# A change to a kernel

A Trainium2 kernel in Tile. Each change is traced through the code before it is run; then its result is given, and at the end why.

## The inputs

From the reference program:

~~~python
D_MODEL = 2048
BATCH = 1
SEQ = 256
DEPTH = 2
N_MIXERS = 2
N_RET_LAYERS = (DEPTH + 1) // 2
N_POOL_LAYERS = DEPTH // 2
EPS = 1e-6
N_RET_HEADS = 8
RET_QK_DIM = D_MODEL
RET_V_DIM = 2 * D_MODEL
RET_HEAD_QK = RET_QK_DIM // N_RET_HEADS
RET_HEAD_V = RET_V_DIM // N_RET_HEADS
RET_GATE_DIM = RET_V_DIM
RET_IN_COLS = 2 * RET_QK_DIM + RET_V_DIM + RET_GATE_DIM
RET_CHUNK = 128
ROPE_BASE = 10000.0
POOL_WIDTH = 2 * D_MODEL
POOL_WINDOWS = (2, 4, 8, 16)
POOL_GROUPS = len(POOL_WINDOWS)
POOL_GROUP_DIM = POOL_WIDTH // POOL_GROUPS
kernel_name = "hybrid_retention_pooling_gated"
_drawn_inputs = setup_inputs
def setup_inputs(seed: int = 0) -> dict:
    key = jax.random.key(seed)
    ks = jax.random.split(key, 13)
    f32 = jnp.float32
    nr, npl = N_RET_LAYERS, N_POOL_LAYERS
    return {
        "x": jax.random.normal(ks[0], (BATCH, SEQ, D_MODEL), f32),
        "ret_norm": 1.0 + 0.05 * jax.random.normal(ks[1], (nr, D_MODEL), f32),
        "ret_w_in": jax.random.normal(ks[2], (nr, D_MODEL, RET_IN_COLS), f32) * D_MODEL ** -0.5,
        "ret_gn": 1.0 + 0.05 * jax.random.normal(ks[3], (nr, RET_V_DIM), f32),
        "ret_w_out": jax.random.normal(ks[4], (nr, RET_V_DIM, D_MODEL), f32) * RET_V_DIM ** -0.5,
        "pool_norm": 1.0 + 0.05 * jax.random.normal(ks[5], (npl, D_MODEL), f32),
        "pool_w_in": jax.random.normal(ks[6], (npl, D_MODEL, 2 * POOL_WIDTH), f32) * D_MODEL ** -0.5,
        "pool_w_grp": jax.random.normal(ks[7], (npl, POOL_GROUPS, POOL_GROUP_DIM, POOL_GROUP_DIM), f32) * POOL_GROUP_DIM ** -0.5,
        "pool_b_grp": 0.01 * jax.random.normal(ks[8], (npl, POOL_GROUPS, POOL_GROUP_DIM), f32),
        "pool_scale": 1.0 + 0.1 * jax.random.normal(ks[9], (npl, POOL_WIDTH), f32),
        "pool_w_out": jax.random.normal(ks[10], (npl, POOL_WIDTH, D_MODEL), f32) * POOL_WIDTH ** -0.5,
        "final_norm": 1.0 + 0.05 * jax.random.normal(ks[11], (D_MODEL,), f32),
    }
def setup_inputs(seed=0):
    import zlib
    import numpy as np
    out = dict(_drawn_inputs(seed))
    spreads = {}
    factors = {'pool_b_grp': 8.0}
    for name, (base, spread) in spreads.items():
        noise = np.random.default_rng([zlib.crc32(name.encode()), seed]).standard_normal(out[name].shape)
        drawn = base * np.exp(spread * noise) if base else spread * noise
        out[name] = __import__('jax').numpy.asarray(drawn.astype(out[name].dtype))
    for name, factor in factors.items():
        out[name] = (out[name] * factor).astype(out[name].dtype)
    return out
~~~

## The kernel

This version passes the check below.

~~~python
from contextlib import ExitStack
import concourse.bass as bass
import concourse.tile as tile
from concourse import mybir
from concourse._compat import with_exitstack
F32 = mybir.dt.float32
F32R = mybir.dt.float32r
I32 = mybir.dt.int32
AF = mybir.ActivationFunctionType
ALU = mybir.AluOpType
P = 128
D = 2048
S = 256
KT = D // P
NH = 8
DV = 512
VT = 2 * D // P
WINDOWS = (2, 4, 8, 16)
NG = len(WINDOWS)
GT = VT // NG
PAD = 8
EPS = 1e-6
UNIT = 2048
HALF = UNIT // 2
@with_exitstack
def kernel_body(
    ctx: ExitStack,
    tc: tile.TileContext,
    xT: bass.AP,
    ret_in: bass.AP,
    ret_out: bass.AP,
    pool_in: bass.AP,
    pool_grp: bass.AP,
    pool_out: bass.AP,
    vecs: bass.AP,
    g_last: bass.AP,
    rope: bass.AP,
    masks: bass.AP,
    icnt: bass.AP,
    ident: bass.AP,
    out: bass.AP,
):
    nc = tc.nc
    const = ctx.enter_context(tc.tile_pool(name="const", bufs=1))
    wpool = ctx.enter_context(tc.tile_pool(name="wpool", bufs=3))
    act = ctx.enter_context(tc.tile_pool(name="act", bufs=1))
    ev = ctx.enter_context(tc.tile_pool(name="ev", bufs=2))
    ps_acc = ctx.enter_context(tc.tile_pool(name="ps_acc", bufs=4, space=bass.MemoryType.PSUM))
    ps_ret = ctx.enter_context(tc.tile_pool(name="ps_ret", bufs=4, space=bass.MemoryType.PSUM))
    def split(hi, lo, src):
        nc.scalar.copy(hi, src)
        nc.vector.tensor_tensor(out=lo, in0=src, in1=hi.bitcast(F32), op=ALU.subtract)
    def split_scaled(hi, lo, src, scale):
        nc.scalar.activation(hi, src, AF.Identity, scale=scale)
        nc.vector.scalar_tensor_tensor(
            out=lo, in0=src, scalar=scale, in1=hi.bitcast(F32), op0=ALU.mult, op1=ALU.subtract
        )
    def weights(src, own=None):
        raw = wpool.tile([P, UNIT], F32, tag="raw", name="raw", bufs=2)
        nc.sync.dma_start(out=raw, in_=src)
        halves = []
        for i in range(2):
            if own is None:
                hi = wpool.tile([P, HALF], F32R, tag="whi", name="whi")
                lo = wpool.tile([P, HALF], F32R, tag="wlo", name="wlo")
            else:
                hi, lo = own[:, i, 0], own[:, i, 1]
            split(hi, lo, raw[:, i * HALF : (i + 1) * HALF])
            halves.append((hi, lo))
        return halves
    def stationary(acc, blocks, moving):
        n = len(blocks)
        for k, (hi, lo) in enumerate(blocks):
            nc.tensor.matmul(acc, hi, moving[:, k], start=(k == 0), stop=False)
            nc.tensor.matmul(acc[:, :S], lo, moving[:, k, 0], start=False, stop=(k == n - 1))
    def blocks_of(halves, n=8):
        return [(hi[:, j * P : (j + 1) * P], lo[:, j * P : (j + 1) * P]) for hi, lo in halves for j in range(n)]
    def joined(dst, acc):
        t = ev.tile([P, S], F32, tag="hl", name="hl", bufs=3)
        nc.scalar.copy(t, acc[:, S:])
        nc.vector.tensor_tensor(out=dst, in0=acc[:, :S], in1=t, op=ALU.add)
    def column_sums(sums):
        sp = ev.tile([P, 2, S], F32R, tag="sp", name="sp", bufs=1)
        split(sp[:, 0], sp[:, 1], sums)
        tot = ps_ret.tile([P, 512], F32, tag="ret", name="tot")
        nc.tensor.matmul(tot[:, :S], ones, sp[:, 0], start=True, stop=False)
        nc.tensor.matmul(tot[:, :S], ones, sp[:, 1], start=False, stop=True)
        return tot[:, :S]
    def rsqrt(dst, a):
        n = a.shape[-1]
        t = ev.tile([P, n], F32, tag=f"rs_t{n}", name="rs_t", bufs=1)
        nc.vector.tensor_scalar(
            out=t.bitcast(I32), in0=a.bitcast(I32), scalar1=1, scalar2=None, op0=ALU.logical_shift_right
        )
        nc.vector.tensor_scalar(
            out=dst.bitcast(I32), in0=t.bitcast(I32), scalar1=-1.0, scalar2=float(0x5F3759DF),
            op0=ALU.mult, op1=ALU.add,
        )
        if n == 1:
            nc.vector.tensor_scalar(out=a, in0=a, scalar1=-0.5, scalar2=None, op0=ALU.mult)
        for _ in range(3):
            if n == 1:
                nc.vector.tensor_scalar(out=t, in0=dst, scalar1=dst, scalar2=a, op0=ALU.mult, op1=ALU.mult)
                nc.vector.tensor_scalar(out=dst, in0=t, scalar1=1.5, scalar2=dst, op0=ALU.add, op1=ALU.mult)
                continue
            nc.vector.tensor_tensor(out=t, in0=dst, in1=dst, op=ALU.mult)
            nc.vector.scalar_tensor_tensor(out=t, in0=t, scalar=-0.5, in1=a, op0=ALU.mult, op1=ALU.mult)
            nc.vector.scalar_tensor_tensor(out=dst, in0=t, scalar=1.5, in1=dst, op0=ALU.add, op1=ALU.mult)
    def rms(dst, src, scale):
        a = ev.tile([P, S], F32, tag="rs_a", name="rs_a", bufs=1)
        nc.vector.tensor_scalar(out=a, in0=src, scalar1=scale, scalar2=EPS, op0=ALU.mult, op1=ALU.add)
        rsqrt(dst, a)
    def wide(ap, n):
        return ap[:, None, :].broadcast_to([P, n, S])
    vec = const.tile([P, 128], F32, name="vec")
    nc.sync.dma_start(out=vec, in_=vecs)
    g_ret, g_pool = vec[:, 0:16], vec[:, 16:32]
    gn, b_grp, scl = vec[:, 32:64], vec[:, 64:96], vec[:, 96:128]
    ones_f = const.tile([P, P], F32, name="ones_f")
    nc.gpsimd.memset(ones_f, 1.0)
    ones = const.tile([P, P], F32R, name="ones")
    nc.scalar.copy(ones, ones_f)
    cold = ps_ret.tile([P, 512], F32, tag="ret", name="cold")
    for _ in range(9):
        nc.tensor.matmul(cold[:, :P], ones_f, ones_f, start=True, stop=True)
    hs = act.tile([P, KT, 2, S], F32R, tag="hs", name="hs")
    with tc.tile_pool(name="rt", bufs=1) as rt:
        xin = act.tile([P, KT * S + 4 * UNIT], F32, tag="os", name="xin")
        raw4 = xin[:, KT * S :].rearrange("p (u f) -> p u f", u=4)
        xin = xin[:, : KT * S].rearrange("p (k s) -> p k s", s=S)
        qk = rt.tile([P, 4, S], F32, tag="qk", name="qk")
        accs = [ps_acc.tile([P, 512], F32, tag="acc", name="acc") for _ in range(4)]
        ssq2 = rt.tile([P, 2, S], F32, tag="tcos", name="ssq2")
        for u in range(4):
            raw = raw4[:, u]
            pieces = ((0, 1), (1, 1), (2, 2)) if u == 0 else ((0, 2), (2, 2))
            for i, n in pieces:
                k = 4 * u + i
                ws = slice(i * 512, (i + n) * 512)
                nc.sync.dma_start(out=xin[:, k : k + n], in_=xT[:, k : k + n])
                nc.sync.dma_start(out=raw[:, ws], in_=ret_in[u][:, ws])
            for i in range(2):
                hi = wpool.tile([P, HALF], F32R, tag="whi", name="whi")
                lo = wpool.tile([P, HALF], F32R, tag="wlo", name="wlo")
                for j in range(2):
                    k = 4 * u + 2 * i + j
                    split_scaled(hs[:, k, 0], hs[:, k, 1], xin[:, k], g_ret[:, k : k + 1])
                    if u == 0 and i == 0:
                        ws = slice(j * 512, (j + 1) * 512)
                        split(hi[:, ws], lo[:, ws], raw[:, ws])
                if u or i:
                    split(hi, lo, raw[:, i * HALF : (i + 1) * HALF])
                for j in range(2):
                    k = 4 * u + 2 * i + j
                    for c in range(4):
                        b = slice((4 * j + c) * P, (4 * j + c + 1) * P)
                        nc.tensor.matmul(accs[c], hi[:, b], hs[:, k], start=(k == 0), stop=False)
                        nc.tensor.matmul(accs[c][:, :S], lo[:, b], hs[:, k, 0], start=False, stop=(k == KT - 1))
                k = 4 * u + 2 * i
                if k == 0:
                    nc.gpsimd.tensor_tensor(out=ssq2, in0=xin[:, k : k + 2], in1=xin[:, k : k + 2], op=ALU.mult)
                else:
                    sq = rt.tile([P, 2, S], F32, tag="osq", name="sq", bufs=2)
                    nc.gpsimd.tensor_tensor(out=sq, in0=xin[:, k : k + 2], in1=xin[:, k : k + 2], op=ALU.mult)
                    nc.gpsimd.tensor_tensor(out=ssq2, in0=ssq2, in1=sq, op=ALU.add)
        idt = const.tile([P, P], F32, name="idt")
        tc.keep_in_program_order(nc.gpsimd.dma_start(out=idt, in_=ident))
        rp = rt.tile([P, 2, S], F32, name="rp")
        tc.keep_in_program_order(nc.gpsimd.dma_start(out=rp, in_=rope))
        ssq = ev.tile([P, S], F32, tag="ssq", name="ssq", bufs=1)
        nc.gpsimd.tensor_tensor(out=ssq, in0=ssq2[:, 0], in1=ssq2[:, 1], op=ALU.add)
        for c in range(4):
            joined(qk[:, c], accs[c])
        rs = rt.tile([P, S], F32, name="rs")
        rms(rs, column_sums(ssq), 1.0 / D)
        rpr = rt.tile([P, 2, S], F32, name="rpr")
        nc.vector.tensor_tensor(out=rpr, in0=rp, in1=wide(rs, 2), op=ALU.mult)
        rst = ps_ret.tile([P, 512], F32, tag="ret", name="rst")
        rsn = rt.tile([P, 2], F32, name="rsn")
        for t in range(2):
            nc.tensor.transpose(rst[:, t * P : (t + 1) * P], rs[:, t * P : (t + 1) * P], idt)
            nc.vector.tensor_copy(rsn[:, t : t + 1], rst[:, t * P : t * P + 1])
        os = act.tile([P, VT, 2, S], F32R, tag="os", name="os")
        unit = 4
        for h in range(NH):
            if h:
                qk = rt.tile([P, 4, S], F32, tag="qk", name="qk")
            for c in range(4 if h else 0):
                blocks = blocks_of(weights(ret_in[unit]))
                unit += 1
                acc = ps_acc.tile([P, 512], F32, tag="acc", name="acc")
                stationary(acc, blocks, hs)
                joined(qk[:, c], acc)
            qs = rt.tile([P, 4, 2, S], F32R, tag="qs", name="qs")
            tcos = rt.tile([P, 2, 2, S], F32, tag="tcos", name="tcos")
            tsin = rt.tile([P, 2, 2, S], F32, tag="tsin", name="tsin")
            nc.vector.tensor_tensor(out=tcos.rearrange("p a b s -> p (a b) s"), in0=qk, in1=wide(rpr[:, 0], 4), op=ALU.mult)
            nc.vector.tensor_tensor(out=tsin.rearrange("p a b s -> p (a b) s"), in0=qk, in1=wide(rpr[:, 1], 4), op=ALU.mult)
            qr = qk.rearrange("p (a b) s -> p a b s", a=2)
            nc.vector.tensor_tensor(out=qr[:, :, 0], in0=tcos[:, :, 0], in1=tsin[:, :, 1], op=ALU.subtract)
            nc.vector.tensor_tensor(out=qr[:, :, 1], in0=tsin[:, :, 0], in1=tcos[:, :, 1], op=ALU.add)
            split(qs[:, :, 0], qs[:, :, 1], qk)
            mk = rt.tile([P, 2, S], F32, tag="mk", name="mk", bufs=2)
            tc.keep_in_program_order(nc.gpsimd.dma_start(out=mk, in_=masks[h]))
            sc = ps_ret.tile([P, 2, S], F32, tag="ret", name="sc")
            for j in range(2):
                n = 0
                for a in range(2):
                    for p, q in ((0, 0), (0, 1), (1, 0)):
                        nc.tensor.matmul(
                            sc[:, j], qs[:, 2 + a, p, j * P : (j + 1) * P], qs[:, a, q],
                            start=(n == 0), stop=(n == 5),
                        )
                        n += 1
            sm = rt.tile([P, 2, S], F32, tag="sm", name="sm")
            nc.vector.tensor_tensor(out=sm, in0=sc, in1=mk, op=ALU.mult)
            ss = rt.tile([P, 2, 2, S], F32R, tag="ss", name="ss")
            split(ss[:, 0], ss[:, 1], sm)
            accv = [ps_acc.tile([P, 512], F32, tag="acc", name="accv") for _ in range(2)]
            for c in range(4):
                halves = weights(ret_in[unit])
                unit += 1
                for i, (hi, lo) in enumerate(halves):
                    for j in range(2):
                        k = 4 * c + 2 * i + j
                        for t in range(2):
                            ts = slice(t * P, (t + 1) * P)
                            ws = slice(j * 512, (j + 1) * 512)
                            nc.tensor.matmul(accv[t], hs[:, k, 0, ts], hi[:, ws], start=(k == 0), stop=False)
                            nc.tensor.matmul(accv[t], hs[:, k, 1, ts], hi[:, ws], start=False, stop=False)
                            nc.tensor.matmul(accv[t], hs[:, k, 0, ts], lo[:, ws], start=False, stop=(k == KT - 1))
            vs = rt.tile([P, 2, 2, DV], F32R, tag="vs", name="vs")
            for t in range(2):
                vt = rt.tile([P, DV], F32, tag="vt", name="vt", bufs=2)
                vm = rt.tile([P, 1], F32, tag="vm", name="vm", bufs=2)
                nc.scalar.activation(vt, accv[t], AF.Identity, scale=rsn[:, t : t + 1], accum_out=vm)
                nc.vector.tensor_scalar(out=vm, in0=vm, scalar1=-1.0 / DV, scalar2=None, op0=ALU.mult)
                nc.scalar.activation(vs[:, t, 0], vt, AF.Identity, bias=vm)
                nc.vector.scalar_tensor_tensor(
                    out=vs[:, t, 1], in0=vt, scalar=vm, in1=vs[:, t, 0].bitcast(F32), op0=ALU.add, op1=ALU.subtract
                )
            po = [ps_ret.tile([P, 2, S], F32, tag="ret", name="po") for _ in range(2)]
            sqs = []
            for b in range(2):
                for e in range(2):
                    cs = slice((2 * b + e) * P, (2 * b + e + 1) * P)
                    n = 0
                    for j in range(2):
                        for p, q in ((0, 0), (0, 1), (1, 0)):
                            nc.tensor.matmul(po[b][:, e], vs[:, j, p, cs], ss[:, q, j], start=(n == 0), stop=(n == 5))
                            n += 1
                sq = rt.tile([P, 2, S], F32, tag="osq", name="osq", bufs=2)
                nc.scalar.activation(sq, po[b], AF.Square)
                sqs.append(sq)
            nc.vector.tensor_tensor(out=sqs[0], in0=sqs[0], in1=sqs[1], op=ALU.add)
            nc.vector.tensor_tensor(out=sqs[0][:, 0], in0=sqs[0][:, 0], in1=sqs[0][:, 1], op=ALU.add)
            ors = rt.tile([P, S], F32, tag="ors", name="ors")
            rms(ors, column_sums(sqs[0][:, 0]), 1.0 / DV)
            gz = rt.tile([P, 4, S], F32, tag="gz", name="gz")
            for c in range(4):
                blocks = blocks_of(weights(ret_in[unit]))
                unit += 1
                acc = ps_acc.tile([P, 512], F32, tag="acc", name="acc")
                stationary(acc, blocks, hs)
                joined(gz[:, c], acc)
                nc.vector.tensor_tensor(out=gz[:, c], in0=gz[:, c], in1=rs, op=ALU.mult)
                nc.scalar.activation(gz[:, c], gz[:, c], AF.Silu)
            nc.vector.tensor_tensor(out=gz, in0=gz, in1=wide(ors, 4), op=ALU.mult)
            for c in range(4):
                e = 4 * h + c
                nc.vector.scalar_tensor_tensor(
                    out=gz[:, c], in0=po[c // 2][:, c % 2], scalar=gn[:, e : e + 1], in1=gz[:, c],
                    op0=ALU.mult, op1=ALU.mult,
                )
            split(os[:, 4 * h : 4 * h + 4, 0], os[:, 4 * h : 4 * h + 4, 1], gz)
    with tc.tile_pool(name="pl", bufs=1) as pl:
        xh = pl.tile([P, KT, S], F32, name="xh")
        ic = pl.tile([P, NG, S], F32, name="ic")
        hs2 = act.tile([P, KT, 2, S], F32R, tag="hs", name="hs2")
        ssq = ev.tile([P, S], F32, tag="ssq", name="ssq2", bufs=1)
        for n in range(KT):
            if n % 2 == 0:
                tc.keep_in_program_order(nc.gpsimd.dma_start(out=xh[:, n : n + 2], in_=xT[:, n : n + 2]))
            blocks = blocks_of(weights(ret_out[2 * n])) + blocks_of(weights(ret_out[2 * n + 1]))
            acc = ps_acc.tile([P, 512], F32, tag="acc", name="acc")
            stationary(acc, blocks, os)
            t = ev.tile([P, S], F32, tag="yo", name="yo")
            joined(t, acc)
            nc.vector.tensor_tensor(out=xh[:, n], in0=xh[:, n], in1=t, op=ALU.add)
            split_scaled(hs2[:, n, 0], hs2[:, n, 1], xh[:, n], g_pool[:, n : n + 1])
            if n == 0:
                nc.gpsimd.tensor_tensor(out=ssq, in0=xh[:, n], in1=xh[:, n], op=ALU.mult)
            else:
                sq = ev.tile([P, S], F32, tag="sq", name="sq")
                nc.gpsimd.tensor_tensor(out=sq, in0=xh[:, n], in1=xh[:, n], op=ALU.mult)
                nc.gpsimd.tensor_tensor(out=ssq, in0=ssq, in1=sq, op=ALU.add)
        rs = pl.tile([P, S], F32, name="rs2")
        rms(rs, column_sums(ssq), 1.0 / D)
        tc.keep_in_program_order(nc.gpsimd.dma_start(out=ic, in_=icnt))
        gs = act.tile([P, VT, 2, S], F32R, tag="os", name="gs")
        ubuf = []
        for i in range(4):
            u = pl.tile([P, PAD + S], F32, name=f"u{i}")
            nc.vector.memset(u[:, :PAD], 0.0)
            ubuf.append(u)
        wbuf = []
        for i in range(4):
            w = pl.tile([P, PAD + S], F32, name=f"w{i}")
            nc.vector.memset(w[:, :PAD], 0.0)
            wbuf.append(w)
        for g, win in enumerate(WINDOWS):
            ms = pl.tile([P, GT, 2, S], F32R, tag="ms", name="ms")
            for c in range(GT):
                blocks = blocks_of(weights(pool_in[2 * GT * g + c]))
                acc = ps_acc.tile([P, 512], F32, tag="acc", name="acc")
                stationary(acc, blocks, hs2)
                u = ubuf[c % 4]
                joined(u[:, PAD:], acc)
                nc.vector.tensor_tensor(out=u[:, PAD:], in0=u[:, PAD:], in1=rs, op=ALU.mult)
                src, step, b = u, 1, 0
                while step < win:
                    dst = wbuf[2 * (c % 2) + b]
                    nc.vector.tensor_tensor(
                        out=dst[:, PAD:], in0=src[:, PAD:], in1=src[:, PAD - step : PAD - step + S], op=ALU.add
                    )
                    src, step, b = dst, 2 * step, 1 - b
                mx = pl.tile([P, S], F32, tag="mx", name="mx", bufs=2)
                nc.vector.tensor_tensor(out=mx, in0=src[:, PAD:], in1=ic[:, g], op=ALU.mult)
                nc.vector.tensor_tensor(out=mx, in0=mx, in1=u[:, PAD:], op=ALU.subtract)
                split(ms[:, c, 0], ms[:, c, 1], mx)
            gz = pl.tile([P, GT, S], F32, tag="gz", name="gz2")
            for c in range(GT):
                blocks = blocks_of(weights(pool_in[2 * GT * g + GT + c]))
                acc = ps_acc.tile([P, 512], F32, tag="acc", name="acc")
                stationary(acc, blocks, hs2)
                joined(gz[:, c], acc)
                nc.vector.tensor_tensor(out=gz[:, c], in0=gz[:, c], in1=rs, op=ALU.mult)
                nc.scalar.activation(gz[:, c], gz[:, c], AF.Silu)
            for c in range(GT // 2):
                halves = weights(pool_grp[GT // 2 * g + c])
                for i in range(2):
                    e = GT * g + 2 * c + i
                    acc = ps_acc.tile([P, 512], F32, tag="acc", name="acc")
                    stationary(acc, blocks_of(halves[i : i + 1]), ms)
                    t = ev.tile([P, S], F32, tag="hl", name="hl", bufs=3)
                    nc.scalar.copy(t, acc[:, S:])
                    m = pl.tile([P, S], F32, tag="m", name="m", bufs=2)
                    nc.vector.scalar_tensor_tensor(
                        out=m, in0=acc[:, :S], scalar=b_grp[:, e : e + 1], in1=t, op0=ALU.add, op1=ALU.add
                    )
                    nc.vector.scalar_tensor_tensor(
                        out=m, in0=m, scalar=scl[:, e : e + 1], in1=gz[:, 2 * c + i], op0=ALU.mult, op1=ALU.mult
                    )
                    split(gs[:, e, 0], gs[:, e, 1], m)
        last = act.tile([P, 3, D], F32, tag="hs", name="last")
        xn, gb = last[:, :2], last[:, 2]
        tc.keep_in_program_order(nc.gpsimd.dma_start(out=gb, in_=g_last))
        for t in range(2):
            for c in range(4):
                turned = ps_ret.tile([P, 512], F32, tag="ret", name="turned")
                for j in range(4):
                    nc.tensor.transpose(turned[:, j * P : (j + 1) * P], xh[:, 4 * c + j, t * P : (t + 1) * P], idt)
                nc.scalar.copy(xn[:, t, c * 512 : (c + 1) * 512], turned)
        own = pl.tile([P, 2, 2, HALF], F32R, tag="ms", name="own")
        part = pl.tile([P, 2, 4], F32, name="part")
        base = pl.tile([P, 2], F32, name="base")
        for c in range(4):
            cs = slice(c * 512, (c + 1) * 512)
            accy = [ps_acc.tile([P, 512], F32, tag="acc", name="accy") for _ in range(2)]
            def rows(half, t):
                ts = slice(t * P, (t + 1) * P)
                hi, lo = halves[half]
                for j in range(2):
                    k = 2 * half + j
                    ws = slice(j * 512, (j + 1) * 512)
                    nc.tensor.matmul(accy[t], gs[:, k, 0, ts], hi[:, ws], start=(k == 0), stop=False)
                    nc.tensor.matmul(accy[t], gs[:, k, 1, ts], hi[:, ws], start=False, stop=False)
                    nc.tensor.matmul(accy[t], gs[:, k, 0, ts], lo[:, ws], start=False, stop=(k == VT - 1))
            halves = []
            for u in range(8):
                halves += weights(pool_out[8 * c + u], own if (c, u) == (3, 7) else None)
                if c < 3 or u < 6:
                    for half in (2 * u, 2 * u + 1):
                        rows(half, 0)
                        rows(half, 1)
            if c == 3:
                with tc.manual_schedule(engines={mybir.EngineType.PE}):
                    for t in range(2):
                        for half in range(12, 16):
                            rows(half, t)
            for t in range(2):
                y = xn[:, t, cs]
                nc.vector.tensor_tensor(out=y, in0=y, in1=accy[t], op=ALU.add)
                sq = pl.tile([P, 512], F32, tag="gz", name="sqn", bufs=1)
                nc.scalar.activation(sq, y, AF.Square, accum_out=part[:, t, c : c + 1])
                if c == 2:
                    nc.vector.tensor_reduce(out=base[:, t : t + 1], in_=part[:, t, :3], op=ALU.add, axis=mybir.AxisListType.X)
                    nc.vector.tensor_scalar(
                        out=base[:, t : t + 1], in0=base[:, t : t + 1], scalar1=1.0 / D, scalar2=EPS,
                        op0=ALU.mult, op1=ALU.add,
                    )
                nc.gpsimd.tensor_tensor(out=y, in0=y, in1=gb[:, cs], op=ALU.mult)
                if c == 3:
                    a = ev.tile([P, 1], F32, tag="rs_a1", name="rs_a", bufs=2)
                    r = ev.tile([P, 1], F32, tag="rs_r1", name="rs_r", bufs=2)
                    nc.vector.tensor_scalar(
                        out=a, in0=part[:, t, c : c + 1], scalar1=1.0 / D, scalar2=base[:, t : t + 1],
                        op0=ALU.mult, op1=ALU.add,
                    )
                    rsqrt(r, a)
                    for q in range(4):
                        ps = slice(q * 512, (q + 1) * 512)
                        piece = xn[:, t, ps]
                        if q == 1 or (q > 1 and t == 0):
                            nc.scalar.activation(piece, piece, AF.Identity, scale=r)
                        else:
                            eng = nc.gpsimd if t == 0 else nc.vector
                            eng.tensor_scalar(out=piece, in0=piece, scalar1=r, scalar2=None, op0=ALU.mult)
                        nc.sync.dma_start(out=out[t][:, ps], in_=piece)
def _layout(inputs):
    import numpy as np
    f = np.float32
    def units(w):
        k, n = w.shape
        w = w.reshape(k // P, P, n // P, P).transpose(2, 1, 0, 3).reshape(n // P, P, k)
        if k == 2 * UNIT:
            w = w.reshape(n // P, P, 2, UNIT).transpose(0, 2, 1, 3)
        elif 2 * k == UNIT:
            w = w.reshape(n // P // 2, 2, P, k).transpose(0, 2, 1, 3)
        return np.ascontiguousarray(w).reshape(-1, P, UNIT)
    def row_units(w):
        w = w.reshape(-1, 4, P, w.shape[1] // DV, DV).transpose(3, 0, 2, 1, 4)
        return np.ascontiguousarray(w).reshape(-1, P, UNIT)
    def by_partition(v):
        return v.reshape(-1, P).T
    w = inputs["ret_w_in"][0]
    q = units(w[:, :D]).reshape(NH, 2, P, UNIT)
    k = units(w[:, D : 2 * D]).reshape(NH, 2, P, UNIT)
    v = row_units(w[:, 2 * D : 4 * D]).reshape(NH, 4, P, UNIT)
    z = units(w[:, 4 * D :]).reshape(NH, 4, P, UNIT)
    ret_in = np.concatenate([q, k, v, z], axis=1).reshape(-1, P, UNIT)
    first = ret_in[:4].reshape(4, P, 4, 4, P).transpose(2, 1, 3, 0, 4).reshape(4, P, UNIT)
    ret_in = np.concatenate([first, ret_in[4:]])
    w = inputs["pool_w_in"][0]
    u = units(w[:, : 2 * D]).reshape(NG, GT, P, UNIT)
    z = units(w[:, 2 * D :]).reshape(NG, GT, P, UNIT)
    pool_in = np.concatenate([u, z], axis=1).reshape(-1, P, UNIT)
    pool_grp = np.concatenate([units(m) for m in inputs["pool_w_grp"][0]])
    vecs = np.concatenate(
        [
            by_partition(inputs["ret_norm"][0]),
            by_partition(inputs["pool_norm"][0]),
            by_partition(inputs["ret_gn"][0]),
            by_partition(inputs["pool_b_grp"][0]),
            by_partition(inputs["pool_scale"][0]),
        ],
        axis=1,
    )
    half = np.arange(P, dtype=f)
    inv = f(10000.0) ** (-half / f(P))
    ang = np.arange(S, dtype=f)[None, :] * inv[:, None]
    rope = np.stack([np.cos(ang), np.sin(ang)], axis=1)
    lg = np.log1p(-np.exp2(f(-5.0) - np.arange(NH, dtype=f)))
    diff = (np.arange(S)[None, None, :] - np.arange(S).reshape(2, P, 1)).astype(f)
    m = np.where(diff[None] >= 0, np.exp(np.maximum(diff, f(0.0))[None] * lg[:, None, None, None]), f(0.0))
    masks = (m * f(1.0 / 16.0)).transpose(0, 2, 1, 3)
    t = np.arange(S)
    icnt = np.stack([f(1.0) / np.minimum(t + 1, w).astype(f) for w in WINDOWS])
    icnt = np.broadcast_to(icnt[None], (P, NG, S))
    return {
        "xT": inputs["x"][0].T.reshape(KT, P, S).transpose(1, 0, 2),
        "ret_in": ret_in,
        "ret_out": units(inputs["ret_w_out"][0]),
        "pool_in": pool_in,
        "pool_grp": pool_grp,
        "pool_out": row_units(inputs["pool_w_out"][0]),
        "vecs": vecs,
        "g_last": np.broadcast_to(inputs["final_norm"], (P, D)),
        "rope": rope,
        "masks": masks,
        "icnt": icnt,
        "ident": np.eye(P, dtype=f),
    }
def kernel(**inputs):
    import numpy as np
    import concourse.bacc as bacc
    from concourse.bass_utils import run_bass_kernel_spmd
    nc = bacc.Bacc("TRN2", target_bir_lowering=False, num_devices=1)
    arrays, args = {}, []
    for name, a in _layout({n: np.asarray(a) for n, a in inputs.items()}).items():
        a = np.ascontiguousarray(a)
        arrays[f"in_{name}"] = a
        args.append(nc.dram_tensor(f"in_{name}", a.shape, mybir.dt.from_np(a.dtype), kind="ExternalInput").ap())
    args.append(nc.dram_tensor("out", (2, P, D), F32, kind="ExternalOutput").ap())
    with tile.TileContext(nc, schedule_with_timeline_sim=True) as tc:
        kernel_body(tc, *args)
    r = run_bass_kernel_spmd(nc, [arrays], core_ids=[0])
    return r.results[0]["out"].reshape(1, S, D)
~~~

## The check

Each version is built for the chip and then run in the instruction-level simulator with its race detector on. The run must end, and the outputs must be finite and agree with the reference within bounds. A version can fail by a data race, a semaphore race, a deadlock, NaN or inf, wrong values, a read of memory that it has not written, or a refusal by the build. The simulator fills memory that was never written with NaN and refuses most reads of bytes that still belong to an earlier tile. Tile gives a tile its slot at its first write; tiles of one tag take their slots in the order in which the code first writes them, while other ready work may be reordered; a deadlock over slots is found when the kernel is built. The race detector takes semaphore waits and drains, with what follows from them, as order. Queue order serves between TensorE's matmuls and transposes, except in the row-tile case below; on another engine it does not order a compute instruction's write after an earlier compute instruction's read, whatever the distance. It also counts as data races, when nothing orders them, two engines on one PSUM bank and 32-partition quadrant, reads included; two matmuls from different row tiles of one tiling mode into one bank and quadrant; and two Pool instructions in which different Q7 cores both read or both write the same 16 partitions, the cores being counted from each operand's start partition. A wait on an engine's compute instruction covers its earlier compute instructions. Most reads of SBUF or PSUM bytes last written under another tensor's name are refused, padding included.

## Change 1, to the kernel above

~~~diff
--- before.py
+++ after.py
@@ -45,8 +45,8 @@
     wpool = ctx.enter_context(tc.tile_pool(name="wpool", bufs=3))
     act = ctx.enter_context(tc.tile_pool(name="act", bufs=1))
     ev = ctx.enter_context(tc.tile_pool(name="ev", bufs=2))
-    ps_acc = ctx.enter_context(tc.tile_pool(name="ps_acc", bufs=4, space=bass.MemoryType.PSUM))
-    ps_ret = ctx.enter_context(tc.tile_pool(name="ps_ret", bufs=4, space=bass.MemoryType.PSUM))
+    ps_acc = ctx.enter_context(tc.tile_pool(name="ps_acc", bufs=3, space=bass.MemoryType.PSUM))
+    ps_ret = ctx.enter_context(tc.tile_pool(name="ps_ret", bufs=5, space=bass.MemoryType.PSUM))
     def split(hi, lo, src):
         nc.scalar.copy(hi, src)
         nc.vector.tensor_tensor(out=lo, in0=src, in1=hi.bitcast(F32), op=ALU.subtract)
@@ -56,7 +56,7 @@
             out=lo, in0=src, scalar=scale, in1=hi.bitcast(F32), op0=ALU.mult, op1=ALU.subtract
         )
     def weights(src, own=None):
-        raw = wpool.tile([P, UNIT], F32, tag="raw", name="raw", bufs=2)
+        raw = wpool.tile([P, UNIT], F32, tag="raw", name="raw", bufs=3)
         nc.sync.dma_start(out=raw, in_=src)
         halves = []
         for i in range(2):
@@ -76,7 +76,7 @@
     def blocks_of(halves, n=8):
         return [(hi[:, j * P : (j + 1) * P], lo[:, j * P : (j + 1) * P]) for hi, lo in halves for j in range(n)]
     def joined(dst, acc):
-        t = ev.tile([P, S], F32, tag="hl", name="hl", bufs=3)
+        t = ev.tile([P, S], F32, tag="hl", name="hl", bufs=2)
         nc.scalar.copy(t, acc[:, S:])
         nc.vector.tensor_tensor(out=dst, in0=acc[:, :S], in1=t, op=ALU.add)
     def column_sums(sums):
@@ -129,7 +129,8 @@
         raw4 = xin[:, KT * S :].rearrange("p (u f) -> p u f", u=4)
         xin = xin[:, : KT * S].rearrange("p (k s) -> p k s", s=S)
         qk = rt.tile([P, 4, S], F32, tag="qk", name="qk")
-        accs = [ps_acc.tile([P, 512], F32, tag="acc", name="acc") for _ in range(4)]
+        accs = [ps_acc.tile([P, 512], F32, tag="acc", name="acc") for _ in range(3)]
+        accs.append(ps_ret.tile([P, 512], F32, tag="ret", name="acc"))
         ssq2 = rt.tile([P, 2, S], F32, tag="tcos", name="ssq2")
         for u in range(4):
             raw = raw4[:, u]
@@ -160,7 +161,7 @@
                 if k == 0:
                     nc.gpsimd.tensor_tensor(out=ssq2, in0=xin[:, k : k + 2], in1=xin[:, k : k + 2], op=ALU.mult)
                 else:
-                    sq = rt.tile([P, 2, S], F32, tag="osq", name="sq", bufs=2)
+                    sq = rt.tile([P, 2, S], F32, tag="mk", name="sq", bufs=2)
                     nc.gpsimd.tensor_tensor(out=sq, in0=xin[:, k : k + 2], in1=xin[:, k : k + 2], op=ALU.mult)
                     nc.gpsimd.tensor_tensor(out=ssq2, in0=ssq2, in1=sq, op=ALU.add)
         idt = const.tile([P, P], F32, name="idt")
@@ -200,21 +201,25 @@
             nc.vector.tensor_tensor(out=qr[:, :, 0], in0=tcos[:, :, 0], in1=tsin[:, :, 1], op=ALU.subtract)
             nc.vector.tensor_tensor(out=qr[:, :, 1], in0=tsin[:, :, 0], in1=tcos[:, :, 1], op=ALU.add)
             split(qs[:, :, 0], qs[:, :, 1], qk)
-            mk = rt.tile([P, 2, S], F32, tag="mk", name="mk", bufs=2)
+            mk = rt.tile([P, S + P], F32, tag="mk", name="mk", bufs=2)
             tc.keep_in_program_order(nc.gpsimd.dma_start(out=mk, in_=masks[h]))
             sc = ps_ret.tile([P, 2, S], F32, tag="ret", name="sc")
-            for j in range(2):
-                n = 0
-                for a in range(2):
-                    for p, q in ((0, 0), (0, 1), (1, 0)):
-                        nc.tensor.matmul(
-                            sc[:, j], qs[:, 2 + a, p, j * P : (j + 1) * P], qs[:, a, q],
-                            start=(n == 0), stop=(n == 5),
-                        )
-                        n += 1
-            sm = rt.tile([P, 2, S], F32, tag="sm", name="sm")
-            nc.vector.tensor_tensor(out=sm, in0=sc, in1=mk, op=ALU.mult)
-            ss = rt.tile([P, 2, 2, S], F32R, tag="ss", name="ss")
+            n = 0
+            for a in range(2):
+                for p, q in ((0, 0), (0, 1), (1, 0)):
+                    nc.tensor.matmul(sc[:, 0], qs[:, 2 + a, p, :P], qs[:, a, q], start=(n == 0), stop=(n == 5))
+                    n += 1
+            n = 0
+            for a in range(2):
+                for p in range(2):
+                    nc.tensor.matmul(sc[:, 1], qs[:, 2 + a, p, P:], qs[:, a, :, P:], start=(n == 0), stop=(n == 3))
+                    n += 1
+            sm = rt.tile([P, S + P], F32, tag="sm", name="sm")
+            nc.scalar.copy(sm[:, S:], sc[:, 1, P:])
+            nc.vector.tensor_tensor(out=sm[:, S:], in0=sc[:, 1, :P], in1=sm[:, S:], op=ALU.add)
+            nc.vector.tensor_tensor(out=sm[:, :S], in0=sc[:, 0], in1=mk[:, :S], op=ALU.mult)
+            nc.vector.tensor_tensor(out=sm[:, S:], in0=sm[:, S:], in1=mk[:, S:], op=ALU.mult)
+            ss = rt.tile([P, 2, S + P], F32R, tag="ss", name="ss")
             split(ss[:, 0], ss[:, 1], sm)
             accv = [ps_acc.tile([P, 512], F32, tag="acc", name="accv") for _ in range(2)]
             for c in range(4):
@@ -227,11 +232,11 @@
                             ts = slice(t * P, (t + 1) * P)
                             ws = slice(j * 512, (j + 1) * 512)
                             nc.tensor.matmul(accv[t], hs[:, k, 0, ts], hi[:, ws], start=(k == 0), stop=False)
-                            nc.tensor.matmul(accv[t], hs[:, k, 1, ts], hi[:, ws], start=False, stop=False)
-                            nc.tensor.matmul(accv[t], hs[:, k, 0, ts], lo[:, ws], start=False, stop=(k == KT - 1))
+                            nc.tensor.matmul(accv[t], hs[:, k, 0, ts], lo[:, ws], start=False, stop=False)
+                            nc.tensor.matmul(accv[t], hs[:, k, 1, ts], hi[:, ws], start=False, stop=(k == KT - 1))
             vs = rt.tile([P, 2, 2, DV], F32R, tag="vs", name="vs")
             for t in range(2):
-                vt = rt.tile([P, DV], F32, tag="vt", name="vt", bufs=2)
+                vt = rt.tile([P, DV], F32, tag="vt", name="vt")
                 vm = rt.tile([P, 1], F32, tag="vm", name="vm", bufs=2)
                 nc.scalar.activation(vt, accv[t], AF.Identity, scale=rsn[:, t : t + 1], accum_out=vm)
                 nc.vector.tensor_scalar(out=vm, in0=vm, scalar1=-1.0 / DV, scalar2=None, op0=ALU.mult)
@@ -239,23 +244,24 @@
                 nc.vector.scalar_tensor_tensor(
                     out=vs[:, t, 1], in0=vt, scalar=vm, in1=vs[:, t, 0].bitcast(F32), op0=ALU.add, op1=ALU.subtract
                 )
-            po = [ps_ret.tile([P, 2, S], F32, tag="ret", name="po") for _ in range(2)]
-            sqs = []
-            for b in range(2):
-                for e in range(2):
-                    cs = slice((2 * b + e) * P, (2 * b + e + 1) * P)
-                    n = 0
-                    for j in range(2):
-                        for p, q in ((0, 0), (0, 1), (1, 0)):
-                            nc.tensor.matmul(po[b][:, e], vs[:, j, p, cs], ss[:, q, j], start=(n == 0), stop=(n == 5))
-                            n += 1
-                sq = rt.tile([P, 2, S], F32, tag="osq", name="osq", bufs=2)
-                nc.scalar.activation(sq, po[b], AF.Square)
-                sqs.append(sq)
-            nc.vector.tensor_tensor(out=sqs[0], in0=sqs[0], in1=sqs[1], op=ALU.add)
-            nc.vector.tensor_tensor(out=sqs[0][:, 0], in0=sqs[0][:, 0], in1=sqs[0][:, 1], op=ALU.add)
+            o = rt.tile([P, 4, S], F32, tag="tcos", name="o")
+            for c in range(4):
+                cs = slice(c * P, (c + 1) * P)
+                po = ps_ret.tile([P, 512], F32, tag="ret", name="po")
+                for n, (p, q) in enumerate(((0, 0), (0, 1), (1, 0))):
+                    nc.tensor.matmul(po[:, :S], vs[:, 0, p, cs], ss[:, q, :S], start=(n == 0), stop=(n == 2))
+                for p in range(2):
+                    nc.tensor.matmul(po[:, S:], vs[:, 1, p, cs], ss[:, :, S:], start=(p == 0), stop=(p == 1))
+                nc.scalar.copy(o[:, c, :P], po[:, :P])
+                nc.vector.tensor_reduce(
+                    out=o[:, c, P:], in_=po[:, P:].rearrange("p (r s) -> p s r", s=P), op=ALU.add, axis=mybir.AxisListType.X
+                )
+            sq = rt.tile([P, 4, S], F32, tag="tsin", name="osq")
+            nc.scalar.activation(sq, o, AF.Square)
+            nc.vector.tensor_tensor(out=sq[:, :2], in0=sq[:, :2], in1=sq[:, 2:], op=ALU.add)
+            nc.vector.tensor_tensor(out=sq[:, 0], in0=sq[:, 0], in1=sq[:, 1], op=ALU.add)
             ors = rt.tile([P, S], F32, tag="ors", name="ors")
-            rms(ors, column_sums(sqs[0][:, 0]), 1.0 / DV)
+            rms(ors, column_sums(sq[:, 0]), 1.0 / DV)
             gz = rt.tile([P, 4, S], F32, tag="gz", name="gz")
             for c in range(4):
                 blocks = blocks_of(weights(ret_in[unit]))
@@ -269,13 +275,12 @@
             for c in range(4):
                 e = 4 * h + c
                 nc.vector.scalar_tensor_tensor(
-                    out=gz[:, c], in0=po[c // 2][:, c % 2], scalar=gn[:, e : e + 1], in1=gz[:, c],
+                    out=gz[:, c], in0=o[:, c], scalar=gn[:, e : e + 1], in1=gz[:, c],
                     op0=ALU.mult, op1=ALU.mult,
                 )
             split(os[:, 4 * h : 4 * h + 4, 0], os[:, 4 * h : 4 * h + 4, 1], gz)
     with tc.tile_pool(name="pl", bufs=1) as pl:
         xh = pl.tile([P, KT, S], F32, name="xh")
-        ic = pl.tile([P, NG, S], F32, name="ic")
         hs2 = act.tile([P, KT, 2, S], F32R, tag="hs", name="hs2")
         ssq = ev.tile([P, S], F32, tag="ssq", name="ssq2", bufs=1)
         for n in range(KT):
@@ -296,7 +301,6 @@
                 nc.gpsimd.tensor_tensor(out=ssq, in0=ssq, in1=sq, op=ALU.add)
         rs = pl.tile([P, S], F32, name="rs2")
         rms(rs, column_sums(ssq), 1.0 / D)
-        tc.keep_in_program_order(nc.gpsimd.dma_start(out=ic, in_=icnt))
         gs = act.tile([P, VT, 2, S], F32R, tag="os", name="gs")
         ubuf = []
         for i in range(4):
@@ -304,12 +308,14 @@
             nc.vector.memset(u[:, :PAD], 0.0)
             ubuf.append(u)
         wbuf = []
-        for i in range(4):
+        for i in range(2):
             w = pl.tile([P, PAD + S], F32, name=f"w{i}")
             nc.vector.memset(w[:, :PAD], 0.0)
             wbuf.append(w)
         for g, win in enumerate(WINDOWS):
             ms = pl.tile([P, GT, 2, S], F32R, tag="ms", name="ms")
+            ic = pl.tile([P, S], F32, tag="ic", name="ic")
+            tc.keep_in_program_order(nc.gpsimd.dma_start(out=ic, in_=icnt[:, g]))
             for c in range(GT):
                 blocks = blocks_of(weights(pool_in[2 * GT * g + c]))
                 acc = ps_acc.tile([P, 512], F32, tag="acc", name="acc")
@@ -319,13 +325,13 @@
                 nc.vector.tensor_tensor(out=u[:, PAD:], in0=u[:, PAD:], in1=rs, op=ALU.mult)
                 src, step, b = u, 1, 0
                 while step < win:
-                    dst = wbuf[2 * (c % 2) + b]
+                    dst = wbuf[b]
                     nc.vector.tensor_tensor(
                         out=dst[:, PAD:], in0=src[:, PAD:], in1=src[:, PAD - step : PAD - step + S], op=ALU.add
                     )
                     src, step, b = dst, 2 * step, 1 - b
-                mx = pl.tile([P, S], F32, tag="mx", name="mx", bufs=2)
-                nc.vector.tensor_tensor(out=mx, in0=src[:, PAD:], in1=ic[:, g], op=ALU.mult)
+                mx = pl.tile([P, S], F32, tag="mx", name="mx")
+                nc.vector.tensor_tensor(out=mx, in0=src[:, PAD:], in1=ic, op=ALU.mult)
                 nc.vector.tensor_tensor(out=mx, in0=mx, in1=u[:, PAD:], op=ALU.subtract)
                 split(ms[:, c, 0], ms[:, c, 1], mx)
             gz = pl.tile([P, GT, S], F32, tag="gz", name="gz2")
@@ -342,9 +348,9 @@
                     e = GT * g + 2 * c + i
                     acc = ps_acc.tile([P, 512], F32, tag="acc", name="acc")
                     stationary(acc, blocks_of(halves[i : i + 1]), ms)
-                    t = ev.tile([P, S], F32, tag="hl", name="hl", bufs=3)
+                    t = ev.tile([P, S], F32, tag="hl", name="hl", bufs=2)
                     nc.scalar.copy(t, acc[:, S:])
-                    m = pl.tile([P, S], F32, tag="m", name="m", bufs=2)
+                    m = pl.tile([P, S], F32, tag="m", name="m")
                     nc.vector.scalar_tensor_tensor(
                         out=m, in0=acc[:, :S], scalar=b_grp[:, e : e + 1], in1=t, op0=ALU.add, op1=ALU.add
                     )
@@ -374,8 +380,8 @@
                     k = 2 * half + j
                     ws = slice(j * 512, (j + 1) * 512)
                     nc.tensor.matmul(accy[t], gs[:, k, 0, ts], hi[:, ws], start=(k == 0), stop=False)
-                    nc.tensor.matmul(accy[t], gs[:, k, 1, ts], hi[:, ws], start=False, stop=False)
-                    nc.tensor.matmul(accy[t], gs[:, k, 0, ts], lo[:, ws], start=False, stop=(k == VT - 1))
+                    nc.tensor.matmul(accy[t], gs[:, k, 0, ts], lo[:, ws], start=False, stop=False)
+                    nc.tensor.matmul(accy[t], gs[:, k, 1, ts], hi[:, ws], start=False, stop=(k == VT - 1))
             halves = []
             for u in range(8):
                 halves += weights(pool_out[8 * c + u], own if (c, u) == (3, 7) else None)
@@ -463,7 +469,8 @@
     lg = np.log1p(-np.exp2(f(-5.0) - np.arange(NH, dtype=f)))
     diff = (np.arange(S)[None, None, :] - np.arange(S).reshape(2, P, 1)).astype(f)
     m = np.where(diff[None] >= 0, np.exp(np.maximum(diff, f(0.0))[None] * lg[:, None, None, None]), f(0.0))
-    masks = (m * f(1.0 / 16.0)).transpose(0, 2, 1, 3)
+    masks = (m * f(1.0 / 16.0)).transpose(0, 2, 1, 3).reshape(NH, P, 2 * S)
+    masks = np.concatenate([masks[:, :, :S], masks[:, :, S + P :]], axis=2)
     t = np.arange(S)
     icnt = np.stack([f(1.0) / np.minimum(t + 1, w).astype(f) for w in WINDOWS])
     icnt = np.broadcast_to(icnt[None], (P, NG, S))
~~~

### Trace

1. Inventory of the hunks.
- PSUM: `ps_acc` 4→3 banks, `ps_ret` 4→5.
- `raw` 2→3 slots; `hl` 3→2 in `joined`.
- First phase: three `acc` tiles plus one tile of tag `ret`.
- Phase-one `sq` moves from tag `osq` to `mk`.
- `mk` becomes [P,384]; the scores for key block 1 cover only queries 128..255; `sm` [P,384], `ss` [P,2,384].
- `accv` matmul order changes; `vt` 2→1 slots.
- `po` becomes four single-bank tiles evacuated to `o` (tag `tcos`); squares go to tag `tsin`; the final product reads `o`.
- `ic` becomes a per-group [P,S] tile; `wbuf` 4→2; `mx` and `m` 2→1; the second `hl` 3→2.
- `rows` swaps two matmuls; `_layout` packs the masks.

2. PSUM space is 3 + 5 = 8 banks, which is all of them. The tag `acc` peaks at three in phase one. Later it holds two `accv` or two `accy`, with one slot spare. The tag `ret` is first written by `cold`, then `accs[3]`, `tot`, `rst`, `sc`. That is five tiles in five slots, with no early reuse.

3. SBUF in bytes per partition, tiny tiles counted as 32.
- const: 4×512 = 2048.
- wpool: 3×8192 + 6×4096 = 49152.
- act: 32768 + 65536 = 98304.
- ev: hl 2048, sp 2048, rs_t 1024, rs_a 1024, ssq 1024, yo 2048, sq 2048, small 160, giving 11424.
- Base: 160928.
- rt: qk, tcos, tsin, gz and mk (2×2048) are 4096 each = 20480; rp 2048, rs 1024, rpr 2048, rsn 32, qs 8192, sm 1536, ss 3072, vs 8192, vt 2048, vm 64, ors 1024. Sum 49760, total 210688.
- pl: xh 16384, rs2 1024, u 4224, w 2112, ms 16384, ic 1024, mx 1024, gz 8192, m 1024, part and base 64. Sum 51456, total 212384.
The usable size is about 208 KiB = 212992. The pl phase leaves 608 bytes. Against the version before, the base grows by 8192 − 1024 = 7168 and pl shrinks by 3072 + 2112 + 1024 + 1024 = 7232, so the peak is 64 bytes below one that already builds. Space holds.

4. Do tags disagree on slot counts? `hl` is 2 in both places, `mk` is 2 in both, and `tcos` and `tsin` use the pool default everywhere. `osq` remains only as a name.

5. Phase one, `sq` in tag `mk`: seven tiles alternate over two slots, each read by the following Pool add. `mk` of head 0 then takes a slot by DMA after that tile's release. Its 1536 bytes are all written by the DMA, and the reads `mk[:, :S]` and `mk[:, S:]` stay within them. The Pool operands all start at partition 0, so each core keeps its own partitions.

6. Scores, group 0: `sc[:, 0]` takes 2×3 = 6 matmuls, start at n=0, stop at n=5. Group 1: a and p give 4 matmuls, stop at n=3. The moving operand `qs[:, a, :, P:]` is [P,2,128], 256 columns into the 256 columns of `sc[:, 1]`. The same form, 3-D moving into a 2-D output, is `hs[:, k]` into `accs[c]`. Does group 1's start damage group 0? The Trainium skill's PSUM page states that the start flag clears bits over the bank and not data; group 0 is complete by then, so its values stay.

7. Values: columns 0..127 of `sc[:, 1]` hold (k_hi+k_lo)·q_hi and 128..255 hold (k_hi+k_lo)·q_lo. `nc.scalar.copy(sm[:, S:], sc[:, 1, P:])` and the add join them. The four products include lo·lo, a tiny gain in accuracy. The dropped part, keys 128..255 with queries 0..127, had diff < 0 and mask 0.

8. Masks: [NH,P,2,S] reshaped to 512 columns. `[:, :, :S]` is block 0, and `[:, :, S + P :]` is columns 384..511, block 1 with queries 128..255. The join is 384 wide, as `mk` is. Each `sm` byte is written before `split` reads it. Each VectorE instruction has at most one PSUM input.

9. Bank sharing on `sc`: ScalarE copies from it, then VectorE reads `sc[:, 1, :P]` and depends on that copy through `sm`. The read of `sc[:, 0]` has no data dependency on the copy. Tile serializes any same-bank pair of two engines within a tensor, and both name `sc`, so an edge exists.

10. Output product: `po[:, :S]` takes 3 matmuls with `ss[:, q, :S]` (key block 0, all queries). `po[:, S:]` takes 2, with the moving operand `ss[:, :, S:]` of [P,2,128]: hi in columns 256..383, lo in 384..511. `po[:, P:]` viewed as r=3, s=128 gives, per query s, block 0's result for query 128+s plus both block-1 parts. The sum is exactly output 128+s. Queries 0..127 need only block 0, taken by the copy of `po[:, :P]`. The reduce input is [P,128,3], X is the innermost axis, and the output is [P,128] fp32 in SBUF. This is a legal VectorE read of PSUM.

11. The riskiest pair: `nc.scalar.copy(o[:, c, :P], po[:, :P])` and the VectorE `tensor_reduce` of `po[:, P:]` touch one bank and all quadrants, on different engines, with no shared output bytes. Read against read collides on the chip. Only Tile's bank tracker can order them. Both reads go through the same tile, and its rule is for any same-bank pair, reads not excepted. The matmuls of the second group also write the bank before either read. A semaphore edge follows, so no conflict is found here.

12. Slots of `ret` per head: `sc`, four `po`, `tot`. For head 0 the sequence is slots 0 cold, 1 accs[3], 2 tot, 3 rst, 4 sc, then `po` in 0..3 and `tot` in 4, after `sc` has been read. Each `po` is released by its own copy and reduce, so nothing waits on later work. Before, `po` was held until the gate product; now `o` carries that.

13. `o` in tag `tcos`: the old `tcos` was last read by the rotary add, which precedes the scores. All of [P,4,S] is written, 128 + 128 columns for c = 0..3, before the Square reads it. `sq` in `tsin` is likewise free. Head 1's `tcos` waits for the four gate products of head 0, all earlier in program order; there is no cycle. The squares sum as (0+2)+(1+3), the same total over 512 features.

14. `vt` with one slot: t=1's activation waits for t=0's VectorE subtraction, which waits only for t=0's ScalarE write of `vs[:, 0, 0]`, issued earlier. No circle. The reordered `accv` and `rows` matmuls keep start at k=0's first and stop at the last k's third.

15. `wbuf`: for win=16 the destinations are w0, w1, w0, w1, the source being `u` at first and then always the other buffer. The padding columns 0..7 are memset and never rewritten; step 8 reads columns 0..255. Reuse by the next c is between VectorE accesses, which Tile tracks.

16. `ic`: the DMA of group 1 waits for group 0's eighth `mx` product, earlier in the program. `icnt[:, g]` is [P,S]. The Pool queue has nothing between that those products need. `mx`, `m` and `hl` with fewer slots wait only on earlier readers.

17. Does a third `raw` slot create a cycle? It only lets loads run ahead. At the tail, halves 12 and 13 hold two of three `whi` slots and 14 and 15 use `own`, so the manual PE order still has its inputs.

18. Weighing: no certain fault was found on any schedule. The riskiest new access is the pair of reads of `po` by ScalarE and VectorE, closed by Tile's serialization of same-bank pairs within one tensor; a data race would be the first alternative if reads escaped it. The forecast is that the version passes.

Verdict before the run: it passes the check (chance of passing: 85 in 100).

### Result

The version passed the check.

## Why change 1 passed

A near version was refused by the build:

~~~text
ValueError: Not enough space for pool "rt" with 58.59375 kb per partition, max_allocated=0 in MemoryType.SB. There was 57.6875 kb per partition left
  Pool allocated at kernel.py:127
  line 503, in kernel: kernel_body(tc, *args)
~~~

From that version to this one (the hunks that bear on the fault; 8 others are left out):

~~~diff
--- before.py
+++ after.py
@@ -57,5 +57,5 @@
         )
     def weights(src, own=None):
-        raw = wpool.tile([P, UNIT], F32, tag="raw", name="raw", bufs=2)
+        raw = wpool.tile([P, UNIT], F32, tag="raw", name="raw", bufs=3)
         nc.sync.dma_start(out=raw, in_=src)
         halves = []
@@ -77,5 +77,5 @@
         return [(hi[:, j * P : (j + 1) * P], lo[:, j * P : (j + 1) * P]) for hi, lo in halves for j in range(n)]
     def joined(dst, acc):
-        t = ev.tile([P, S], F32, tag="hl", name="hl", bufs=3)
+        t = ev.tile([P, S], F32, tag="hl", name="hl", bufs=2)
         nc.scalar.copy(t, acc[:, S:])
         nc.vector.tensor_tensor(out=dst, in0=acc[:, :S], in1=t, op=ALU.add)
@@ -233,9 +233,9 @@
                             ws = slice(j * 512, (j + 1) * 512)
                             nc.tensor.matmul(accv[t], hs[:, k, 0, ts], hi[:, ws], start=(k == 0), stop=False)
-                            nc.tensor.matmul(accv[t], hs[:, k, 1, ts], hi[:, ws], start=False, stop=False)
-                            nc.tensor.matmul(accv[t], hs[:, k, 0, ts], lo[:, ws], start=False, stop=(k == KT - 1))
+                            nc.tensor.matmul(accv[t], hs[:, k, 0, ts], lo[:, ws], start=False, stop=False)
+                            nc.tensor.matmul(accv[t], hs[:, k, 1, ts], hi[:, ws], start=False, stop=(k == KT - 1))
             vs = rt.tile([P, 2, 2, DV], F32R, tag="vs", name="vs")
             for t in range(2):
-                vt = rt.tile([P, DV], F32, tag="vt", name="vt", bufs=2)
+                vt = rt.tile([P, DV], F32, tag="vt", name="vt")
                 vm = rt.tile([P, 1], F32, tag="vm", name="vm", bufs=2)
                 nc.scalar.activation(vt, accv[t], AF.Identity, scale=rsn[:, t : t + 1], accum_out=vm)
@@ -245,5 +245,5 @@
                     out=vs[:, t, 1], in0=vt, scalar=vm, in1=vs[:, t, 0].bitcast(F32), op0=ALU.add, op1=ALU.subtract
                 )
-            o = rt.tile([P, 4, S], F32, tag="o", name="o")
+            o = rt.tile([P, 4, S], F32, tag="tcos", name="o")
             for c in range(4):
                 cs = slice(c * P, (c + 1) * P)
@@ -257,5 +257,5 @@
                     out=o[:, c, P:], in_=po[:, P:].rearrange("p (r s) -> p s r", s=P), op=ALU.add, axis=mybir.AxisListType.X
                 )
-            sq = rt.tile([P, 4, S], F32, tag="osq", name="osq")
+            sq = rt.tile([P, 4, S], F32, tag="tsin", name="osq")
             nc.scalar.activation(sq, o, AF.Square)
             nc.vector.tensor_tensor(out=sq[:, :2], in0=sq[:, :2], in1=sq[:, 2:], op=ALU.add)
~~~

Space in `rt` was the easiest thing to break. The near version gave `o` and `osq` their own tags and `vt` two slots. That adds 4096 + 4096 + 2048 bytes to this version's 49760, giving 60000, exactly the message's 58.59375 kb. It had 57.6875 kb, or 59072 bytes, left.

Here `o = rt.tile([P, 4, S], F32, tag="tcos", name="o")` and `sq = rt.tile([P, 4, S], F32, tag="tsin", name="osq")` reuse rotary buffers, and `vt` has one slot. The third `raw` slot takes 8192 more from the base and the smaller `hl` returns 1024, so 51904 bytes remain for 49760. Keeping either own tag would need 53856 and be refused (not run).

The aliasing is sound: the rotary subtract and add read the old `tcos` and `tsin` before the scores exist, and all of `o` is written before the Square.

The message and code decide the space. The split read of `po` by ScalarE and VectorE rests on the language's rule that Tile serializes same-bank pairs of two engines within a tensor.

On a chip. No chip run of this version is shown, and a pass in the simulator leaves that open.

The trace in hindsight. Steps 3 and 13 decided it: the byte sum and the reuse of `tcos` and `tsin`.

Step 3 is false in "The pl phase leaves 608 bytes". The near base recounts to 153760; adding the reported 59072 gives 212832, so the room after this base is 51904, and `pl` at 51456 leaves 448. Its comparison with the passing kernel, 64 bytes lower at the peak, recounts correctly.

Step 11 rested on Tile's stated rule, not on a printed edge; the clean run with the race detector settles that doubt for this build. The pass also settles the slot questions in steps 12, 14 and 17.

To carry over. When a change gives a pool new tiles while another pool that stays open grows, add up every phase in bytes. For each tile moved onto an old tag, find the old tile's last read and confirm that it precedes the new first write without a circular wait.
